# A change to a kernel

A Trainium2 kernel in Tile. Each change is traced through the code before it is run; then its result is given, and at the end why.

## The inputs

From the reference program:

~~~python
D_MODEL = 2048
BATCH = 1
SEQ = 256
DEPTH = 1
ATT_HEAD_DIM = 64
ATT_Q_HEADS = 16
ATT_KV_HEADS = 4
ATT_GROUP = ATT_Q_HEADS // ATT_KV_HEADS
WINDOW = 128
ATT_BLOCK = WINDOW
ATT_WIDTH = ATT_Q_HEADS * ATT_HEAD_DIM
KV_WIDTH = ATT_KV_HEADS * ATT_HEAD_DIM
POOL_WINDOWS = (2, 4, 8, 16)
POOL_GROUPS = len(POOL_WINDOWS)
POOL_WIDTH = D_MODEL // 2
POOL_GROUP_DIM = POOL_WIDTH // POOL_GROUPS
D_INNER = D_MODEL
SSM_HEAD_DIM = 64
SSM_HEADS = D_INNER // SSM_HEAD_DIM
SSM_GROUPS = 4
HEADS_PER_GROUP = SSM_HEADS // SSM_GROUPS
D_STATE = 128
CONV_K = 4
CHUNK = 128
CONV_CH = D_INNER + 2 * SSM_GROUPS * D_STATE
N_BRANCH = 3
D_FF = -(-8 * D_MODEL // (3 * 256)) * 256
EPS = 1e-6
IN_WIDTHS = (ATT_WIDTH, KV_WIDTH, KV_WIDTH, POOL_WIDTH, D_INNER, CONV_CH, SSM_HEADS, N_BRANCH * D_MODEL)
IN_COLS = sum(IN_WIDTHS)
kernel_name = 'hybrid_gated_swa_pool_ssd_block'
_drawn_inputs = setup_inputs
def setup_inputs(seed: int = 0) -> dict:
    key = jax.random.key(seed)
    ks = jax.random.split(key, 24)
    f32 = jnp.float32
    def nrm(k, shape, scale):
        return jax.random.normal(k, shape, f32) * scale
    dt0 = jnp.exp(jax.random.uniform(ks[6], (DEPTH, SSM_HEADS), f32, np.log(1e-3), np.log(1e-1)))
    dt_bias = dt0 + jnp.log(-jnp.expm1(-dt0))
    a_log = jnp.log(jax.random.uniform(ks[7], (DEPTH, SSM_HEADS), f32, 1.0, 16.0))
    return {
        'x': nrm(ks[0], (BATCH, SEQ, D_MODEL), 1.0),
        'ln1_w': 1.0 + nrm(ks[1], (DEPTH, D_MODEL), 0.05),
        'w_in': nrm(ks[2], (DEPTH, D_MODEL, IN_COLS), D_MODEL ** -0.5),
        'attn_sink': nrm(ks[3], (DEPTH, ATT_Q_HEADS), 0.5),
        'conv_w': nrm(ks[4], (DEPTH, CONV_K, CONV_CH), CONV_K ** -0.5),
        'conv_b': nrm(ks[5], (DEPTH, CONV_CH), 0.02),
        'dt_bias': dt_bias,
        'a_log': a_log,
        'd_skip': 1.0 + nrm(ks[8], (DEPTH, SSM_HEADS), 0.1),
        'ssm_norm_w': 1.0 + nrm(ks[9], (DEPTH, D_INNER), 0.05),
        'pool_w': nrm(ks[10], (DEPTH, POOL_GROUPS, POOL_GROUP_DIM, POOL_GROUP_DIM), POOL_GROUP_DIM ** -0.5),
        'pool_scale': 1.0 + nrm(ks[11], (DEPTH, POOL_WIDTH), 0.1),
        'w_attn_br': nrm(ks[12], (DEPTH, ATT_WIDTH, D_MODEL), ATT_WIDTH ** -0.5),
        'w_pool_br': nrm(ks[13], (DEPTH, POOL_WIDTH, D_MODEL), POOL_WIDTH ** -0.5),
        'w_ssm_br': nrm(ks[14], (DEPTH, D_INNER, D_MODEL), D_INNER ** -0.5),
        'w_out': nrm(ks[15], (DEPTH, D_MODEL, D_MODEL), D_MODEL ** -0.5),
        'ln2_w': 1.0 + nrm(ks[16], (DEPTH, D_MODEL), 0.05),
        'w_gate_up': nrm(ks[17], (DEPTH, D_MODEL, 2 * D_FF), D_MODEL ** -0.5),
        'w_down': nrm(ks[18], (DEPTH, D_FF, D_MODEL), D_FF ** -0.5),
        'final_w': 1.0 + nrm(ks[19], (D_MODEL,), 0.05),
    }
def setup_inputs(seed=0):
    import zlib
    import numpy as np
    out = dict(_drawn_inputs(seed))
    spreads = {}
    factors = {'attn_sink': 8.0, 'conv_b': 4.188}
    for name, (base, spread) in spreads.items():
        noise = np.random.default_rng([zlib.crc32(name.encode()), seed]).standard_normal(out[name].shape)
        drawn = base * np.exp(spread * noise) if base else spread * noise
        out[name] = __import__('jax').numpy.asarray(drawn.astype(out[name].dtype))
    for name, factor in factors.items():
        out[name] = (out[name] * factor).astype(out[name].dtype)
    return out
~~~

## The kernel

This version passes the check below. Parts that the changes do not touch are left out, as marked.

~~~python
from collections import deque
from contextlib import ExitStack
import numpy as np
import concourse.bass as bass
import concourse.tile as tile
from concourse import mybir
from concourse._compat import with_exitstack
F32 = mybir.dt.float32
F32R = mybir.dt.float32r
AF = mybir.ActivationFunctionType
ALU = mybir.AluOpType
AX = mybir.AxisListType
P = 128
D = 2048
SEQ = 256
T = SEQ // P
EPS = 1e-6
KD = D // P
HD = 64
KVH = 4
QG = 4
C_Q = 0
C_K = 1024
C_V = 1280
C_U = 1536
C_Z = 2560
C_XBC = 4608
C_DT = 7680
C_G = 7712
NB = 512
POOL_WINDOWS = (2, 4, 8, 16)
PADW = 16
SSM_HEADS = 32
GROUPS = 4
HPG = 8
DFF = 5632
FB = DFF // NB
SHARE = 1.4 / 1024
FF_PARTS = (range(0, 4), range(4, 8), range(8, FB))
NEG = -1e30
K_LE = 0
K_GT = 128
K_MC = 256
K_MP = 384
K_IV = 512
K_N = K_IV + 4 * PADW
def constants():
    c = np.zeros((P, K_N), np.float32)
    r = np.arange(P)
    c[:, K_LE:K_LE + P] = r[:, None] <= r[None, :]
    c[:, K_GT:K_GT + P] = r[:, None] > r[None, :]
    c[:, K_MC:K_MC + P] = np.where(r[None, :] > r[:, None], 0.0, NEG)
    c[:, K_MP:K_MP + P] = np.where(r[None, :] <= r[:, None], 0.0, NEG)
    for g, w in enumerate(POOL_WINDOWS):
        n = np.minimum(np.arange(PADW) + 1, w).astype(np.float32)
        c[:, K_IV + g * PADW:K_IV + (g + 1) * PADW] = np.float32(1.0) / n
    return np.concatenate([np.eye(P, dtype=np.float32), c], axis=1)
@with_exitstack
def hybrid_block(ctx: ExitStack, tc: tile.TileContext, ins, out):
    nc = tc.nc
    pe, dve, act, pool, sp = nc.tensor, nc.vector, nc.scalar, nc.gpsimd, nc.sync
    const = ctx.enter_context(tc.tile_pool(name="const", bufs=1))
    wpool = ctx.enter_context(tc.tile_pool(name="wpool", bufs=1))
    work = ctx.enter_context(tc.tile_pool(name="work", bufs=1))
    small = ctx.enter_context(tc.tile_pool(name="small", bufs=1))
    dram = ctx.enter_context(tc.tile_pool(name="dram", bufs=1, space=bass.MemoryType.DRAM))
    early_pool = ExitStack()
    early = early_pool.enter_context(tc.tile_pool(name="early", bufs=1))
    ps_acc = ctx.enter_context(tc.tile_pool(name="ps_acc", bufs=4, space=bass.MemoryType.PSUM))
    ps_tr = ctx.enter_context(tc.tile_pool(name="ps_tr", bufs=2, space=bass.MemoryType.PSUM))
    ps_sm = ctx.enter_context(tc.tile_pool(name="ps_sm", bufs=2, space=bass.MemoryType.PSUM))
    def k4(shape, dt=F32, name="k4"):
        return work.tile([P, *shape], dt, tag="k4", name=name, bufs=22)
    def k2(shape, dt=F32, name="k2", tag="k2", bufs=6):
        return work.tile([P, *shape], dt, tag=tag, name=name, bufs=bufs)
    def k1(shape, dt=F32, name="k1", tag="k1", bufs=6):
        return early.tile([P, *shape], dt, tag=tag, name=name, bufs=bufs)
    def tiny(shape, name, bufs=2):
        return small.tile([P, *shape], F32, tag=name, name=name, bufs=bufs)
    def acc():
        return ps_acc.tile([P, NB], F32, tag="acc", name="acc")
    def tr():
        return ps_tr.tile([P, NB], F32, tag="tr", name="tr")
    def sm():
        return ps_sm.tile([P, NB], F32, tag="sm", name="sm")
    def bc(ap, shape):
        while ap.ndim < len(shape):
            ap = ap.unsqueeze(ap.ndim)
        return ap.broadcast_to(shape)
    tasks = deque()
    spare = [0.0]
    def later(fn, cost=0.0):
        tasks.append((fn, cost))
    def pause(cost):
        tasks.append((lambda: None, cost))
    def side(share):
        spare[0] = min(spare[0] + share, 4.0)
        if tasks and spare[0] > 0:
            fn, cost = tasks.popleft()
            spare[0] -= cost
            fn()
    def finish_tasks():
        while tasks:
            tasks.popleft()[0]()
        spare[0] = 0.0
    def split(src, hi, lo, scale=None):
        if scale is None:
            a = act.copy(hi, src)
            b = dve.tensor_tensor(lo, src, hi.bitcast(F32), ALU.subtract)
        else:
            a = act.activation(hi, src, AF.Copy, scale=scale)
            b = dve.scalar_tensor_tensor(lo, src, scale, hi.bitcast(F32), ALU.mult, ALU.subtract)
        return a.ins, b.ins
    def weights(loads, shape, pieces=2):
        raw = wpool.tile([P, *shape], F32, tag="raw", name="raw", bufs=3)
        for to, src in loads:
            sp.dma_start(to(raw), src)
        n, cols = shape
        parts = []
        for h in range(pieces):
            a, b = h * (n // pieces), (h + 1) * (n // pieces)
            hi = wpool.tile([P, b - a, cols], F32R, tag="whi", name="whi", bufs=5)
            lo = wpool.tile([P, b - a, cols], F32R, tag="wlo", name="wlo", bufs=5)
            split(raw[:, a:b], hi, lo)
            parts.append((a, b, hi, lo))
        return parts
    def rows(w, k0, n, c0, cols):
        return w[k0 * P:(k0 + n) * P, c0:c0 + cols].rearrange("(k p) c -> p k c", p=P)
    def turned(w, k0, n, c0, cols):
        return [
            (b, w[(k0 + b) * P:(k0 + b + 4) * P, c0:c0 + cols].rearrange("(p k) c -> p k c", k=4))
            for b in range(0, n, 4)
        ]
    def turned_loads(w, k0, c0, cols):
        return lambda i, n: [
            ((lambda r, b=b: r[:, b:b + 4, :]), src) for b, src in turned(w, k0 + i, n, c0, cols)
        ]
    class Pairs:
        def __init__(self, n, name):
            self.t = [k4([2, 2, SEQ], F32R, name) for _ in range(n // 2)]
        def need(self, k):
            pass
        def both(self, k):
            return self.t[k // 2][:, k % 2].rearrange("p a s -> p (a s)")
        def hi(self, k):
            return self.t[k // 2][:, k % 2, 0, :]
        def lo(self, k):
            return self.t[k // 2][:, k % 2, 1, :]
    class Parts:
        def __init__(self, n, name):
            self.waiting = set()
            self.t = [
                (k4([4, SEQ], F32R, f"{name}_hi"), k4([4, SEQ], F32R, f"{name}_lo")) for _ in range(n // 4)
            ]
        def need(self, k):
            while k // 4 in self.waiting:
                tasks.popleft()[0]()
        def hi(self, k):
            return self.t[k // 4][0][:, k % 4, :]
        def lo(self, k):
            return self.t[k // 4][1][:, k % 4, :]
        def two(self, k):
            hi, lo = self.t[k // 4]
            return hi[:, k % 4:k % 4 + 2, :], lo[:, k % 4:k % 4 + 2, :]
    def three(o, xh, xl, yh, yl, first, last):
        pe.matmul(o, lhsT=xh, rhs=yh, start=first, stop=False)
        pe.matmul(o, lhsT=xh, rhs=yl, start=False, stop=False)
        pe.matmul(o, lhsT=xl, rhs=yh, start=False, stop=last)
    def tokens_block(a, nk, loads_of, cols, accs=None):
        accs = accs or [acc() for _ in range(T)]
        step = 8 if cols <= 256 else 4
        for i in range(0, nk, step):
            n = min(step, nk - i)
            a.need(i)
            pieces = weights(loads_of(i, n), [n, cols])
            for s, e, hi, lo in pieces:
                for t in range(T):
                    tok = slice(t * P, (t + 1) * P)
                    for j in range(e - s):
                        k = i + s + j
                        three(
                            accs[t][:, :cols], a.hi(k)[:, tok], a.lo(k)[:, tok], hi[:, j, :], lo[:, j, :],
                            k == 0, k == nk - 1,
                        )
                side((e - s) * cols * SHARE)
        return accs
    def plain_loads(w, k0, c0, cols):
        return lambda i, n: [(lambda r: r[:, :, :], rows(w, k0 + i, n, c0, cols))]
    def block_forms(a, pairs):
        out = {}
        def forms_of(p):
            y = k2([2, T, P], F32, "fy")
            for k in range(2):
                dve.tensor_tensor(
                    y[:, k].rearrange("p t s -> p (t s)"),
                    a.hi(2 * p + k).bitcast(F32), a.lo(2 * p + k).bitcast(F32), ALU.add,
                )
            f = k2([4, P], F32, "ff4")
            dve.tensor_tensor(f[:, 1], y[:, 0, 1], y[:, 1, 1], ALU.subtract)
            dve.tensor_tensor(f[:, 2], f[:, 1], y[:, 0, 0], ALU.subtract)
            dve.tensor_tensor(f[:, 0], f[:, 2], y[:, 1, 0], ALU.add)
            dve.tensor_tensor(f[:, 3], y[:, 0, 0], y[:, 0, 1], ALU.subtract)
            t = late.tile([P, 2, 4, P], F32R, tag="forms", name="forms", bufs=4)
            split(f, t[:, 0], t[:, 1])
            out[p] = t
        for p in pairs:
            later(lambda p=p: forms_of(p), 3.0)
        return out
    def block_loads(w, k, cols, moved):
        k0 = k // 4 * 4
        return [
            (
                (lambda r, j=j: r[:, 2 * j:2 * j + 2, :]),
                turned(w, k0, 4, c, NB)[0][1][:, k - k0:k - k0 + 2, :] if moved else rows(w, k, 2, c, NB),
            )
            for j, c in enumerate(cols)
        ]
    def block_weights(loads):
        raw = late.tile([P, 4, NB], F32, tag="sraw", name="sraw", bufs=1)
        for to, src in loads:
            sp.dma_start(to(raw), src)
        vu = late.tile([P, 2, NB], F32, tag="vu", name="vu", bufs=1)
        out = []
        def part(src):
            hi = wpool.tile([P, 2, NB], F32R, tag="whi", name="whi", bufs=5)
            lo = wpool.tile([P, 2, NB], F32R, tag="wlo", name="wlo", bufs=5)
            split(src, hi, lo)
            out.extend((hi[:, i], lo[:, i]) for i in range(2))
        part(raw[:, 0:2])
        dve.tensor_tensor(vu, raw[:, 0::3], raw[:, 2:3].broadcast_to([P, 2, NB]), ALU.add)
        part(vu)
        dve.tensor_tensor(raw[:, 2], vu[:, 0], raw[:, 3], ALU.add)
        dve.tensor_tensor(raw[:, 0], raw[:, 2], raw[:, 1], ALU.add)
        part(raw[:, 0::2])
        hi = late.tile([P, NB], F32R, tag="shi", name="shi", bufs=2)
        lo = late.tile([P, NB], F32R, tag="slo", name="slo", bufs=2)
        split(raw[:, 3], hi, lo)
        out.append((hi, lo))
        return out
    def two_blocks(a, forms, w, k0, cols, nk, moved=True):
        if forms is None:
            q2, q4, q3, q8 = tr(), tr(), sm(), sm()
            seven, s1, u2, u3, s5 = [], None, None, None, None
        else:
            q1, q7, q5, q6 = tr(), tr(), sm(), sm()
            q2, q4, q3, q8 = acc(), acc(), acc(), acc()
            seven = [0, 1]
        plain = list(range(len(seven), nk // 2))
        share = len(plain) // max(len(seven), 1)
        order = [] if seven else plain
        for i, p in enumerate(seven):
            order += [p] + plain[i * share:(i + 1) * share]
        for p in order:
            ka, kb = 2 * p, 2 * p + 1
            a.need(ka)
            if p in seven:
                while p not in forms:
                    tasks.popleft()[0]()
                f = forms[p]
                b11, b21, v, u, z, w_, b22 = block_weights(block_loads(w, k0 + ka, cols, moved))
                first, last = p == seven[0], p == seven[-1]
                tok = [slice(t * P, (t + 1) * P) for t in range(T)]
                def form(i):
                    return f[:, 0, i], f[:, 1, i]
                def tile_(k, t):
                    return a.hi(k)[:, tok[t]], a.lo(k)[:, tok[t]]
                for q, x, y, ends in (
                    (q1, tile_(ka, 0), b11, True),
                    (q7, form(3), u, True),
                    (q5, form(1), v, True),
                    (q6, form(2), w_, True),
                    (q2, tile_(kb, 0), b21, False),
                    (q4, tile_(kb, 1), z, False),
                    (q3, form(0), b22, False),
                ):
                    three(q, *x, *y, first, last and ends)
                if last:
                    s1, u2, u3, s5 = (k2([NB], F32, n) for n in ("s1", "u2", "u3", "s5"))
                    act.copy(s1, q1)
                    dve.tensor_tensor(u2, q6, s1, ALU.add)
                    dve.tensor_tensor(u3, q7, u2, ALU.add)
                    dve.tensor_tensor(s5, q5, u2, ALU.subtract)
                    dve.tensor_tensor(u2, q5, u3, ALU.subtract)
            else:
                for j, (_, _, hi, lo) in enumerate(weights(block_loads(w, k0 + ka, cols, moved), [4, NB])):
                    for t in range(T):
                        q = ((q2, q4), (q3, q8))[j][t]
                        for k in range(2):
                            xh, xl = a.hi(ka + k)[:, t * P:(t + 1) * P], a.lo(ka + k)[:, t * P:(t + 1) * P]
                            three(
                                q, xh, xl, hi[:, k], lo[:, k],
                                (q is q8 or not seven) and p == plain[0] and k == 0, p == plain[-1] and k == 1,
                            )
                    side(0.9 * 1024 * SHARE)
        return ((q2, s1), (q4, u3)), ((q3, s5), (q8, u2))
    def channels_piece(accs, a, k0, hi, lo):
        for j in range(hi.shape[1]):
            k = k0 + j
            for c in range(2):
                cols = slice(c * P, (c + 1) * P)
                pe.matmul(accs[c], lhsT=hi[:, j, cols], rhs=a.both(k), start=k == 0, stop=False)
                pe.matmul(accs[c][:, :SEQ], lhsT=lo[:, j, cols], rhs=a.hi(k), start=False, stop=k == KD - 1)
    def channels_sums(accs):
        sums = []
        for a_ in accs:
            s_ = k1([SEQ], F32, "cs", "cs", 3)
            act.copy(s_, a_[:, SEQ:])
            dve.tensor_tensor(s_, a_[:, :SEQ], s_, ALU.add)
            sums.append(s_)
        return sums
    def channels_block(a, loads_of):
        accs = [acc() for _ in range(2)]
        for i in range(0, KD, 8):
            for s, e, hi, lo in weights(loads_of(i), [8, 256]):
                channels_piece(accs, a, i + s, hi, lo)
                side((e - s) * 256 * SHARE)
        return channels_sums(accs)
    def plain_loads_c(w, c0):
        return lambda i: [(lambda r: r[:, :, :], rows(w, i, 8, c0, 256))]
    w_in = ins["w_in"][0]
    x_in = ins["x"][0].rearrange("(t p) c -> p t c", p=P)
    ones = const.tile([P, P], F32, name="ones")
    pool.memset(ones, 1.0)
    def keep_warm(n):
        p = sm()
        for _ in range(n):
            pe.matmul(p[:, :P], lhsT=ones, rhs=ones, start=True, stop=True)
    keep_warm(9)
    ident = const.tile([P, P], F32, name="ident")
    cst = early.tile([P, K_N], F32, name="cst")
# ... lines 331 to 333 left out
    VEC = {}
# ... lines 335 to 338 left out
    def vec_load(name):
        a, n = VEC[name]
        pool.dma_start(vec[a:a + n, 0, :], ins[name][0].rearrange("(a c) -> a c", c=P))
    act.dma_start(ident, ins["cst"][:, :P])
    ln1 = k2([P], F32, "ln1")
    act.dma_start(ln1[:KD, :], ins["ln1_w"][0].rearrange("(a c) -> a c", c=P))
    act.activation(tiny([1], "junk1"), ones[:, :1], AF.Square)
    vecs = const.tile([P, n_vec + 96], F32, name="vecs")
    vt = sm()
    ln1c = const.tile([P, KD], F32, name="ln1c")
    pe.transpose(vt[:, :KD], ln1[:KD, :], ident[:KD, :KD])
    dve.tensor_copy(ln1c, vt[:, :KD])
    def vcol(name, i):
        return vecs[:, VEC[name][0] + i:VEC[name][0] + i + 1]
    def convw(tap, i):
        c = n_vec + tap * 24 + i
        return vecs[:, c:c + 1]
    def rsqrt(ss, n, shape, name, more=EPS):
        v = tiny(shape, f"{name}_v", 1)
        r = tiny(shape, f"{name}_r", 1)
        q = tiny(shape, f"{name}_q", 1)
        dve.tensor_scalar(v, ss, 1.0 / n, more, ALU.mult, ALU.add)
        act.activation(r, v, AF.Sqrt)
        dve.reciprocal(r, r)
        dve.scalar_tensor_tensor(q, r, -0.5, r, ALU.mult, ALU.mult)
        dve.tensor_tensor(q, q, v, ALU.mult)
        dve.scalar_tensor_tensor(r, q, 1.5, r, ALU.add, ALU.mult)
        return r
    def transposed(block, k0, dst, scale=None):
        for kk in range(0, 4, 2):
            p = tr().rearrange("p (k s) -> p k s", k=2)
            for k in range(2):
                for t in range(T):
                    pe.transpose(
                        p[:, k, t * P:(t + 1) * P], block[:, t, (kk + k) * P:(kk + k + 1) * P], ident
                    )
            if scale is None:
                hi, lo = dst.two(k0 + kk)
                last = split(p, hi, lo)
            else:
                for k in range(2):
                    kt = k0 + kk + k
                    last = split(p[:, k, :], dst.hi(kt), dst.lo(kt), scale(kt))
        return last
    def turn(block, k0, dst, scale=None, queue=sp):
        mid = k4([4, T, P], F32, "mid")
        dst.waiting.add(k0 // 4)
        def move():
            for i in range(4):
                for j in range(4):
                    queue.dma_start(mid[32 * j:32 * j + 32, i], block[32 * i:32 * i + 32, :, j * P:(j + 1) * P])
        def parts():
            tt = k4([4, SEQ], F32, "tt")
            for t in range(T):
                dve.transpose(
                    tt.rearrange("p k (t i s) -> p t i k s", t=T, i=4)[:, t],
                    mid[:, :, t].rearrange("p i (c k) -> p i k c", k=4),
                )
            if scale is None:
                hi, lo = dst.t[k0 // 4]
                split(tt, hi, lo)
            else:
                for k in range(4):
                    split(tt[:, k, :], dst.hi(k0 + k), dst.lo(k0 + k), scale(k0 + k))
            dst.waiting.discard(k0 // 4)
        later(move)
        pause(5.0 if queue is sp else 7.0)
        later(parts, 3.8)
    h = Pairs(KD, "h")
    ss1 = tiny([T, 4], "ss1", 1)
    h_last = []
    def h_chunk(j):
        h_last[:] = transposed(xs4[j], 4 * j, h, lambda k: ln1c[:, k:k + 1])
    def x_squares(j):
        for t in range(T):
            junk = k2([NB], F32, "junk")
            if t:
                act.activation(junk, xs4[j][:, t, :], AF.Square, accum_out=ss1[:, t, j:j + 1])
            else:
                dve.scalar_tensor_tensor(
                    junk, xs4[j][:, t, :], 1.0, xs4[j][:, t, :], ALU.mult, ALU.mult, accum_out=ss1[:, t, j:j + 1]
                )
    le = cst[:, K_LE:K_LE + P]
    heads = const.tile([P, 3, SSM_HEADS], F32, name="heads")
    sink = const.tile([P, 16], F32, name="sink")
    nsink = const.tile([P, 16], F32, name="nsink")
    upto = const.tile([P, T, SSM_HEADS], F32, name="upto")
    upto_rows = dram.tile([T, SSM_HEADS, P], F32, name="upto_rows")
    rst = const.tile([P, SEQ], F32, name="rst")
    for name in VEC:
        vec_load(name)
    pool.dma_start(vec[:96, 1, :], ins["conv_w"][0].rearrange("k (a c) -> (k a) c", c=P))
    for i, name in enumerate(("dt_bias", "a_log", "d_skip")):
        pool.dma_start(heads[:, i, :], ins[name][0].partition_broadcast(P))
    pool.dma_start(sink, ins["attn_sink"][0].partition_broadcast(P))
    pool.dma_start(cst, ins["cst"][:, P:])
    norms = const.tile([P, 2, KD], F32, name="norms")
    for i, name in enumerate(("ssm_norm_w", "ln2_w")):
        pool.dma_start(
            norms[:, i].rearrange("p (b k) -> p b k", k=4),
            ins[name][0].rearrange("(b p k) -> p b k", p=P, k=4),
        )
    def vdt_loads(i, n):
        return [
            (lambda r: r[:, :, 0:256], rows(w_in, i, n, C_V, 256)),
            (lambda r: r[:, :, 256:288], rows(w_in, i, n, C_DT, 32)),
        ]
    vdt, kb = [acc() for _ in range(T)], [sm() for _ in range(2)]
    def vdt_piece(i, n):
        for s, e, hi, lo in weights(vdt_loads(i, n), [n, 288]):
            for t in range(T):
                tok = slice(t * P, (t + 1) * P)
                for j in range(e - s):
                    k = i + s + j
                    three(
                        vdt[t][:, :288], h.hi(k)[:, tok], h.lo(k)[:, tok], hi[:, j, :], lo[:, j, :],
                        k == 0, k == KD - 1,
                    )
    def k_piece(i):
        for s, e, hi, lo in weights([(lambda r: r[:, :, :], rows(w_in, i, 4, C_K, 256))], [4, 256], 1):
            channels_piece(kb, h, i, hi, lo)
    with tc.manual_schedule(engines={sp.engine}):
        sp.dma_start(xs4[0][:, :, :256], x_in[:, :, 0:256])
        sp.dma_start(xs4[0][:, :, 256:], x_in[:, :, 256:NB])
        h_chunk(0)
        keep_warm(4)
        vdt_piece(0, 2)
        vdt_piece(2, 2)
        for j in range(4):
# ... lines 468 to 470 left out
            if j < 3:
                sp.dma_start(xs4[j + 1], x_in[:, :, (j + 1) * NB:(j + 2) * NB])
                h_chunk(j + 1)
                vdt_piece(4 * (j + 1), 4)
# ... lines 475 to 478 left out
    for t in range(T):
        dve.tensor_scalar(diag[:, t, :], ident, rstd1[:, t:t + 1], None, ALU.mult)
    rp = tr()
    pe.matmul(rp[:, :SEQ], lhsT=ones, rhs=diag.rearrange("p a b -> p (a b)"), start=True, stop=True)
    dve.tensor_copy(rst, rp[:, :SEQ])
    v = early.tile([P, T, 256], F32, tag="v", name="v", bufs=1)
    dt_in = tiny([T, SSM_HEADS], "dt_in", 1)
    for t, a in enumerate(vdt):
        act.mul(v[:, t, :], a[:, 0:256], rstd1[:, t:t + 1])
        dve.scalar_tensor_tensor(
# ... lines 489 to 494 left out
    def times():
# ... lines 496 to 501 left out
        with tc.issue_after(first.ins):
            ea = const.tile([P, SSM_HEADS], F32, name="ea")
            act.activation(ea, heads[:, 1, :], AF.Exp)
        dve.tensor_scalar(s_, e_, 2.0, None, ALU.add)
        dve.reciprocal(s_, s_)
        dve.tensor_tensor(s_, s_, e_, ALU.mult)
# ... lines 508 to 510 left out
        for m in range(top - 4, 0, -2):
            dve.tensor_tensor(pl, pl, s2, ALU.mult)
            dve.tensor_scalar(pl, pl, 2.0 / m, None, ALU.add)
        dve.tensor_tensor(pl, pl, s_, ALU.mult)
        done = dve.scalar_tensor_tensor(dt, dt_in, 0.0, pl, ALU.max, ALU.add)
        dve.scalar_tensor_tensor(dta, dt, -1.0, ea.unsqueeze(1).broadcast_to([P, *hs]), ALU.mult, ALU.mult)
        with tc.issue_after(done.ins):
            dve.tensor_scalar(nsink, sink, -1.0, None, ALU.mult)
    def times_sums():
# ... lines 520 to 535 left out
    def vec_turn():
        vt2 = sm()
        pe.transpose(vt2[:, :n_vec], vec[:n_vec, 0, :], ident[:n_vec, :n_vec])
        pe.transpose(vt2[:, P:P + 96], vec[:96, 1, :], ident[:96, :96])
        dve.tensor_copy(vecs[:, :n_vec], vt2[:, :n_vec])
        dve.tensor_copy(vecs[:, n_vec:], vt2[:, P:P + 96])
# ... lines 542 to 559 left out
    def att_scores(j):
        for n in range(T):
# ... lines 562 to 564 left out
            S = k4([QG, w], F32, "S")
# ... lines 566 to 599 left out
    def att_turn(j, n):
        for s in range(n + 1):
            p = tr()
            for i in range(QG):
                pe.transpose(p[:, i * P:(i + 1) * P], att_s[j, n][:, i, s * P:(s + 1) * P], ident)
            pt = k2([QG, P], F32, "pt")
            (act.copy if s else dve.tensor_copy)(pt.rearrange("p a b -> p (a b)"), p)
            att_p[j, n, s] = pt.rearrange("p (i two) q -> p two i q", two=2)
# ... lines 608 to 626 left out
        later(lambda j=j: (att_turn(j, 0), att_turn(j, 1)), 1.2)
        later(lambda j=j: att_values(j), 0.6)
    done = [0]
    def note():
        done[0] = 1
    later(note)
    def conv(a, ci, dst):
        x = k1([SEQ], F32, "cx", "cv", 4)
        c = k1([SEQ], F32, "cv", "cv", 4)
        dve.tensor_tensor(x, a[:, :SEQ], rst, ALU.mult)
        act.activation(c, x, AF.Identity, scale=convw(3, ci), bias=vcol("conv_b", ci))
        for tap in (2, 1, 0):
            d = 3 - tap
            dve.scalar_tensor_tensor(
                c[:, d:], x[:, :SEQ - d], convw(tap, ci), c[:, d:], ALU.mult, ALU.add
            )
        act.activation(dst, c, AF.Silu)
    BT, CT = [], []
# ... lines 645 to 650 left out
    def mix_rows(g):
        for c in range(T):
            mt = mix[c, g] = k4([HPG, P], F32, "mt")
            pool.dma_start(
                mt.rearrange("p a b -> p (a b)"),
                upto_rows[c, g * HPG:(g + 1) * HPG, :].rearrange("h l -> (h l)").partition_broadcast(P),
            )
    def mix_decays(c, g):
        mt = mix[c, g]
        for i in range(HPG):
            k = g * HPG + i
            act.activation(mt[:, i, :], mt[:, i, :], AF.Relu, scale=-1.0, bias=upto[:, c, k:k + 1])
        act.activation(mt, mt, AF.Exp, scale=-1.0)
    def mix_product(c, g):
        tok = slice(c * P, (c + 1) * P)
        p = sm()
        pe.matmul(p[:, :P], lhsT=BT[g][:, tok], rhs=CT[g][:, tok], start=True, stop=True)
        cb = k1([P], F32, "cb", "cb", 2)
        dve.tensor_tensor(cb, p[:, :P], le, ALU.mult)
        mt = mix[c, g]
        dve.tensor_tensor(mt, mt, cb.unsqueeze(1).broadcast_to([P, HPG, P]), ALU.mult)
    bnat = early.tile([P, GROUPS, P], F32, tag="bnat", name="bnat", bufs=1)
    def b_turn():
        p = tr()
        for g in range(GROUPS):
            pe.transpose(p[:, g * P:(g + 1) * P], BT[g][:, :P], ident)
        act.copy(bnat.rearrange("p a b -> p (a b)"), p)
# ... lines 678 to 680 left out
    def heads_of(ap):
        return ap.rearrange("p (h d) -> p h d", h=HPG)
    def ssd_turn(g, xT, rows_):
        src = xT.rearrange("p k (c j t) -> p c k j t", c=T, j=4)
        to = ys[g].rearrange("p c (k i s) -> p c k i s", k=4, i=4)
        for i in rows_:
            for j in range(4):
                dve.transpose(to[32 * j:32 * j + 32, :, :, i, :], src[32 * i:32 * i + 32, :, :, j, :])
    def ssd_x(c, g):
        yv = heads_of(ys[g][:, c, :])
        xdt = xdts[c, g] = k2([HPG, HD], F32, "xdt")
        dve.tensor_tensor(xdt, yv, bc(dt[:, c, g * HPG:(g + 1) * HPG], hv), ALU.mult)
        pool.tensor_tensor(yv, yv, bc(heads[:, 2, g * HPG:(g + 1) * HPG], hv), ALU.mult)
    def ssd_diag(c, g):
        p = sm()
        xdt, mt = xdts[c, g], mix[c, g]
        for i in range(HPG):
            pe.matmul(p[:, i * HD:(i + 1) * HD], lhsT=mt[:, i, :], rhs=xdt[:, i, :], start=True, stop=True)
        dve.tensor_tensor(ys[g][:, c, :], p, ys[g][:, c, :], ALU.add)
        if c == 0:
            dve.tensor_tensor(xdt, xdt, bc(dec[:, 1, g * HPG:(g + 1) * HPG], hv), ALU.mult)
    def ssd_state(g):
        p = sm()
        pe.matmul(p, lhsT=bnat[:, g, :], rhs=xdts[0, g].rearrange("p a b -> p (a b)"), start=True, stop=True)
        st = sts[g] = k2([NB], F32, "st")
        act.copy(st, p)
    def ssd_off(g):
        p = sm()
        pe.matmul(p, lhsT=CT[g][:, P:], rhs=sts[g], start=True, stop=True)
        off = k2([HPG, HD], F32, "off")
        dve.tensor_tensor(off, heads_of(p), bc(dec[:, 0, g * HPG:(g + 1) * HPG], hv), ALU.mult)
        yv = heads_of(ys[g][:, 1, :])
        pool.tensor_tensor(yv, yv, off, ALU.add)
    later(b_turn)
    for g in range(GROUPS):
        xT = k4([4, SEQ], F32, "xT")
        for b in range(2):
            for c, a in enumerate(channels_block(h, plain_loads_c(w_in, C_XBC + 512 * g + 256 * b))):
                conv(a, 4 * g + 2 * b + c, xT[:, 2 * b + c, :])
            spare[0] -= 3.4
        def start(g=g, xT=xT):
            ys.append(k4([T, NB], F32, "y"))
            ssd_turn(g, xT, (0, 1))
        later(lambda g=g: mix_rows(g))
        later(start, 2.7)
        later(lambda g=g: mix_decays(0, g))
        later(lambda g=g, xT=xT: ssd_turn(g, xT, (2, 3)), 2.7)
        later(lambda g=g: mix_product(0, g), 1.4)
        later(lambda g=g: (mix_decays(1, g), ssd_x(0, g)), 0.6)
        later(lambda g=g: (mix_product(1, g), ssd_x(1, g)), 2.0)
        later(lambda g=g: ssd_diag(0, g), 1.2)
        later(lambda g=g: (ssd_diag(1, g), ssd_state(g)), 0.6)
        later(lambda g=g: ssd_off(g), 0.6)
    m4 = []
    def gate(br, j):
        sg = k4([T, NB], F32, "sg")
        for t, a in enumerate(tokens_block(h, KD, plain_loads(w_in, 0, C_G + br * D + j * NB, NB), NB)):
            act.activation(sg[:, t, :], a, AF.Sigmoid, scale=rstd1[:, t:t + 1])
        return sg
    def two_gates(br, j):
        c0 = C_G + br * D + j * NB
        return [gate_of(sums) for sums in two_blocks(h, h_forms, w_in, 0, (c0, c0 + NB), KD, False)]
    def gate_of(sums):
        sg = k4([T, NB], F32, "sg")
        for t, (q, more) in enumerate(sums):
            dve.tensor_tensor(more, q, more, ALU.add)
            act.activation(sg[:, t, :], more, AF.Sigmoid, scale=rstd1[:, t:t + 1])
        return sg
    def branch(br, j, a_parts, w, sg, banks=None):
        if br == 0:
            m4.append(k4([T, NB], F32, "m"))
        nk = w.shape[0] // P
        for t, a in enumerate(tokens_block(a_parts, nk, plain_loads(w, 0, j * NB, NB), NB, banks)):
            if br == 0:
                dve.tensor_tensor(m4[j][:, t, :], a, sg[:, t, :], ALU.mult)
            else:
                dve.tensor_tensor(sg[:, t, :], a, sg[:, t, :], ALU.mult)
                pool.tensor_tensor(m4[j][:, t, :], m4[j][:, t, :], sg[:, t, :], ALU.add)
    def two_branches(j, sgs):
        for n, sums in enumerate(two_blocks(ssm, s_forms[0], ins["w_ssm_br"][0], 0, (j * NB, (j + 1) * NB), KD)):
            for t, (q, more) in enumerate(sums):
                dve.tensor_tensor(more, q, more, ALU.add)
                dve.tensor_tensor(more, more, sgs[n][:, t, :], ALU.mult)
                dve.tensor_tensor(m4[j + n][:, t, :], m4[j + n][:, t, :], more, ALU.add)
    for j in range(4):
        sg = gate(0, j)
        while not done[0]:
            tasks.popleft()[0]()
        branch(0, j, att, ins["w_attn_br"][0], sg)
    finish_tasks()
    po = Parts(8, "po")
    def pool_mix(pair):
        pw = ins["pool_w"][0].rearrange("g (c p) d -> p (g c) d", p=P)
        g0 = pair[0][0]
        w2 = weights([(lambda r: r[:, :, :], pw[:, 2 * g0:2 * g0 + 4])], [4, 256])
        for (g, mhi, mlo), (_, _, wh, wl) in zip(pair, w2):
            p = sm().rearrange("p (k s) -> p k s", k=2)
            for d in range(2):
                cols = slice(d * P, (d + 1) * P)
                for c in range(2):
                    three(p[:, d, :], wh[:, c, cols], wl[:, c, cols], mhi[:, c, :], mlo[:, c, :], c == 0, c == 1)
            for d in range(2):
                k = 2 * g + d
                split(p[:, d, :], po.hi(k), po.lo(k), vcol("pool_scale", k))
    pair = []
    for g, win in enumerate(POOL_WINDOWS):
        U = k4([2, PADW + SEQ], F32, "U")
        pool.memset(U[:, :, :PADW], 0.0)
        for c, a in enumerate(channels_block(h, plain_loads_c(w_in, C_U + 256 * g))):
            dve.tensor_tensor(U[:, c, PADW:], a[:, :SEQ], rst, ALU.mult)
        src, sh = U, 1
        while sh < win:
            s = k4([2, PADW + SEQ], F32, "Us")
            lo_ = 2 * sh - 1
            pool.tensor_tensor(s[:, :, lo_:], src[:, :, lo_:], src[:, :, lo_ - sh:PADW + SEQ - sh], ALU.add)
            src, sh = s, 2 * sh
        mx = k2([2, SEQ], F32, "mx")
        sv = src[:, :, PADW:]
        dve.scalar_tensor_tensor(mx, sv, 1.0 / win, U[:, :, PADW:], ALU.mult, ALU.subtract)
        fx = tiny([2, PADW], "fx")
        iv = cst[:, K_IV + g * PADW:K_IV + (g + 1) * PADW].unsqueeze(1).broadcast_to([P, 2, PADW])
        dve.tensor_tensor(fx, sv[:, :, :PADW], iv, ALU.mult)
        dve.tensor_tensor(mx[:, :, :PADW], fx, U[:, :, PADW:2 * PADW], ALU.subtract)
        hi, lo = k2([2, SEQ], F32R, "mx_hi"), k2([2, SEQ], F32R, "mx_lo")
        split(mx, hi, lo)
        pair.append((g, hi, lo))
        if g % 2:
            pause(9.0)
            later(lambda pair=pair: pool_mix(pair), 2.4)
            pair = []
    sg = gate(1, 0)
    finish_tasks()
    early_pool.close()
    late = ctx.enter_context(tc.tile_pool(name="late", bufs=1))
    h_forms = block_forms(h, (0, 1))
    branch(1, 0, po, ins["w_pool_br"][0], sg)
    sgs = two_gates(1, 1)
    branch(1, 1, po, ins["w_pool_br"][0], sgs[0], [tr(), tr()])
    branch(1, 2, po, ins["w_pool_br"][0], sgs[1], [sm(), sm()])
    ssg = tiny([T, GROUPS], "ssg", 1)
    ssm = Parts(KD, "ssm")
    s_forms = []
    def gated(g, accs, in_place=False):
        for t, a in enumerate(accs):
            sz = a if in_place else k2([NB], F32, "sz")
            act.activation(sz, a, AF.Silu, scale=rstd1[:, t:t + 1])
            dve.tensor_tensor(ys[g][:, t, :], ys[g][:, t, :], sz, ALU.mult)
            junk = k2([NB], F32, "junk")
            act.activation(junk, ys[g][:, t, :], AF.Square, accum_out=ssg[:, t, g:g + 1])
        def finish():
            rstd = rsqrt(ssg[:, :, g], NB, [T], "rsg")
            for t in range(T):
                dve.tensor_scalar(ys[g][:, t, :], ys[g][:, t, :], rstd[:, t:t + 1], None, ALU.mult)
        later(finish, 1.5)
        turn(ys[g], 4 * g, ssm, lambda k: norms[:, 0, k:k + 1], pool)
        if g == 0:
            s_forms.append(block_forms(ssm, (0, 1)))
    both = two_blocks(h, h_forms, w_in, 0, (C_G + D + 3 * NB, C_Z), KD, False)
    sg = gate_of(both[0])
    for q, more in both[1]:
        dve.tensor_tensor(more, q, more, ALU.add)
    gated(0, [more for _, more in both[1]], True)
    branch(1, 3, po, ins["w_pool_br"][0], sg, [tr(), tr()])
    for g in range(1, GROUPS):
        gated(g, tokens_block(h, KD, plain_loads(w_in, 0, C_Z + g * NB, NB), NB))
    sgs = two_gates(2, 0)
    finish_tasks()
    two_branches(0, sgs)
    sgs = two_gates(2, 2)
    mp = Parts(KD, "mp")
    for j in range(2):
        turn(m4[j], 4 * j, mp, queue=pool)
    two_branches(2, sgs)
    for j in range(2, 4):
        turn(m4[j], 4 * j, mp, queue=pool)
    x2 = []
    for j in range(4):
        xj = k4([T, NB], F32, "x2")
        pool.dma_start(xj, x_in[:, :, j * NB:(j + 1) * NB])
        x2.append(xj)
    ss2 = tiny([T, 4], "ss2", 1)
    x2p = Parts(KD, "x2p")
    forms = []
    def residual(j, accs):
        for t, a in enumerate(accs):
            dve.tensor_tensor(x2[j][:, t, :], a, x2[j][:, t, :], ALU.add)
            junk = k2([NB], F32, "junk")
            act.activation(junk, x2[j][:, t, :], AF.Square, accum_out=ss2[:, t, j:j + 1])
        turn(x2[j], 4 * j, x2p, lambda k: norms[:, 1, k:k + 1], pool)
        if j == 0:
            forms.append(block_forms(x2p, (0, 1)))
    w_out = ins["w_out"][0]
    for n, sums in enumerate(two_blocks(mp, None, w_out, 0, (0, NB), KD)):
        residual(n, [q for q, _ in sums])
    for j in range(2, 4):
        residual(j, tokens_block(mp, KD, turned_loads(w_out, 0, j * NB, NB), NB))
    ssum2 = tiny([T], "ssum2", 1)
    dve.tensor_reduce(ssum2, ss2, AX.X, ALU.add)
    rstd2 = rsqrt(ssum2, D, [T], "rs2")
    wgu, wd = ins["w_gate_up"][0], ins["w_down"][0]
    fw = []
    ss3 = tiny([T, 4], "ss3", 1)
    def down(j, c0, cols, i, accs):
        for t, a in enumerate(accs):
            x_ = x2[j][:, t, c0:c0 + cols]
            dve.tensor_tensor(x_, a[:, :cols], x_, ALU.add)
            if i is not None:
                junk = k2([cols], F32, "junk")
                act.activation(junk, x_, AF.Square, accum_out=ss3[:, t, i:i + 1])
                for c in range(c0, c0 + cols, 256):
                    dve.tensor_tensor(
                        x2[j][:, t, c:c + 256], x2[j][:, t, c:c + 256], fw[(j * NB + c) // 256], ALU.mult
                    )
    for some in FF_PARTS:
        f = Parts(4 * len(some), "f")
        for i, b in enumerate(some):
            a_ = k4([T, NB], F32, "ff")
            gates, ups = two_blocks(x2p, forms[0], wgu, 0, (b * NB, DFF + b * NB), KD)
            for t, (q, more) in enumerate(gates):
                dve.tensor_tensor(more, q, more, ALU.add)
                act.activation(a_[:, t, :], more, AF.Silu, scale=rstd2[:, t:t + 1])
            if b == FB - 1:
                act.activation(tiny([1], "junk1"), a_[:, 1, :1], AF.Square)
                act.activation(tiny([1], "junk1"), rstd2[:, :1], AF.Sqrt)
            for t, (q, more) in enumerate(ups):
                dve.tensor_tensor(more, q, more, ALU.add)
                dve.scalar_tensor_tensor(
                    a_[:, t, :], more, rstd2[:, t:t + 1], a_[:, t, :], ALU.mult, ALU.mult
                )
            turn(a_, 4 * i, f)
            if i == 0:
                f_forms = block_forms(f, (0, 1))
        k0, nk = 4 * some[0], 4 * len(some)
        last = some[-1] == FB - 1
        if last:
            for i in range(2):
                fw4 = k4([4, 256], F32, "fw")
                sp.dma_start(
                    fw4.rearrange("p a c -> p (a c)"),
                    ins["final_w"][i * 1024:(i + 1) * 1024].partition_broadcast(P),
                )
                fw.extend(fw4[:, c, :] for c in range(4))
        for j in (0,) if last else (0, 2):
            sums = two_blocks(f, f_forms, wd, k0, (j * NB, (j + 1) * NB), nk)
            for n in range(2):
                for q, more in sums[n]:
                    dve.tensor_tensor(more, q, more, ALU.add)
            for n in range(2):
                down(j + n, 0, NB, j + n if last else None, [more for _, more in sums[n]])
    down(2, 0, NB, 2, tokens_block(f, nk, turned_loads(wd, k0, 2 * NB, NB), NB, [tr(), tr()]))
    down(3, 0, 256, 3, tokens_block(f, nk, turned_loads(wd, k0, 3 * NB, 256), 256, [sm(), sm()]))
    wl = []
    for i in range(0, nk, 8):
        n = min(8, nk - i)
        raw = wpool.tile([P, n, 256], F32, tag="raw", name="raw", bufs=3)
        for b, src in turned(wd, k0 + i, n, 3 * NB + 256, 256):
            sp.dma_start(raw[:, b:b + 4, :], src)
        for b in range(0, n, 4):
            hi, lo = k4([4, 256], F32R, "wl_hi"), k4([4, 256], F32R, "wl_lo")
            split(raw[:, b:b + 4], hi, lo)
            wl.append((hi, lo))
    part = tiny([T], "part", 1)
    dve.tensor_reduce(part, ss3, AX.X, ALU.add)
    dve.tensor_scalar(part, part, 1.0 / D, EPS, ALU.mult, ALU.add)
    halves = tiny([T], "halves", 1)
    dve.tensor_scalar(halves, part, -0.5, None, ALU.mult)
    out_v = out[0].rearrange("(t p) c -> p t c", p=P)
    for t in range(T):
        tok = slice(t * P, (t + 1) * P)
        o = acc()[:, :256]
        for k in range(nk):
            hi, lo = wl[k // 4]
            three(o, f.hi(k)[:, tok], f.lo(k)[:, tok], hi[:, k % 4, :], lo[:, k % 4, :], k == 0, k == nk - 1)
        x_ = x2[3][:, t, 256:]
        dve.tensor_tensor(x_, o, x_, ALU.add)
        junk = k2([256], F32, "junk")
        ss = tiny([1], "ss_last")
        dve.scalar_tensor_tensor(junk, x_, 1.0, x_, ALU.mult, ALU.mult, accum_out=ss)
        rstd, more = tiny([1], "rs3_r"), part[:, t:t + 1]
# ... lines 960 to 976 left out
_INS = [
# ... lines 978 to 981 left out
def kernel(**inputs):
# ... lines 983 to 988 left out
    for name, a in given.items():
        arrays[f"in_{name}_dram"] = a
        aps[name] = nc.dram_tensor(f"in_{name}_dram", a.shape, mybir.dt.from_np(a.dtype), kind="ExternalInput").ap()
    out = nc.dram_tensor("out_0_dram", (1, SEQ, D), F32, kind="ExternalOutput").ap()
# ... lines 993 to 997 left out
~~~

## The check

Each version is built for the chip and then run in the instruction-level simulator with its race detector on. The run must end, and the outputs must be finite and agree with the reference within bounds. A version can fail by a data race, a semaphore race, a deadlock, NaN or inf, wrong values, a read of memory that it has not written, or a refusal by the build. The simulator fills memory that was never written with NaN and refuses most reads of bytes that still belong to an earlier tile. Tile gives a tile its slot at its first write; tiles of one tag take their slots in the order in which the code first writes them, while other ready work may be reordered; a deadlock over slots is found when the kernel is built.

## Change 1, to the kernel above

~~~diff
--- before.py
+++ after.py
@@ -88,17 +88,21 @@
             ap = ap.unsqueeze(ap.ndim)
         return ap.broadcast_to(shape)
     tasks = deque()
-    spare = [0.0]
-    def later(fn, cost=0.0):
-        tasks.append((fn, cost))
+    spare, pieces = [0.0], [0]
+    def later(fn, cost=0.0, ready=None):
+        tasks.append((fn, cost, ready))
     def pause(cost):
-        tasks.append((lambda: None, cost))
+        later(lambda: None, cost)
     def side(share):
+        pieces[0] += 1
         spare[0] = min(spare[0] + share, 4.0)
-        if tasks and spare[0] > 0:
-            fn, cost = tasks.popleft()
-            spare[0] -= cost
-            fn()
+        if spare[0] > 0:
+            for i, (fn, cost, ready) in enumerate(tasks):
+                if ready is None or ready():
+                    del tasks[i]
+                    spare[0] -= cost
+                    fn()
+                    return
     def finish_tasks():
         while tasks:
             tasks.popleft()[0]()
@@ -137,6 +141,7 @@
         ]
     class Pairs:
         def __init__(self, n, name):
+            self.waiting = set()
             self.t = [k4([2, 2, SEQ], F32R, name) for _ in range(n // 2)]
         def need(self, k):
             pass
@@ -204,7 +209,7 @@
             split(f, t[:, 0], t[:, 1])
             out[p] = t
         for p in pairs:
-            later(lambda p=p: forms_of(p), 3.0)
+            later(lambda p=p: forms_of(p), 3.0, lambda p=p: p // 2 not in a.waiting)
         return out
     def block_loads(w, k, cols, moved):
         k0 = k // 4 * 4
@@ -237,14 +242,13 @@
         split(raw[:, 3], hi, lo)
         out.append((hi, lo))
         return out
-    def two_blocks(a, forms, w, k0, cols, nk, moved=True):
+    def two_blocks(a, forms, w, k0, cols, nk, moved=True, seven=(0, 1)):
         if forms is None:
             q2, q4, q3, q8 = tr(), tr(), sm(), sm()
             seven, s1, u2, u3, s5 = [], None, None, None, None
         else:
             q1, q7, q5, q6 = tr(), tr(), sm(), sm()
             q2, q4, q3, q8 = acc(), acc(), acc(), acc()
-            seven = [0, 1]
         plain = list(range(len(seven), nk // 2))
         share = len(plain) // max(len(seven), 1)
         order = [] if seven else plain
@@ -383,7 +387,9 @@
     def turn(block, k0, dst, scale=None, queue=sp):
         mid = k4([4, T, P], F32, "mid")
         dst.waiting.add(k0 // 4)
+        moved = []
         def move():
+            moved.append(pieces[0])
             for i in range(4):
                 for j in range(4):
                     queue.dma_start(mid[32 * j:32 * j + 32, i], block[32 * i:32 * i + 32, :, j * P:(j + 1) * P])
@@ -402,8 +408,7 @@
                     split(tt[:, k, :], dst.hi(k0 + k), dst.lo(k0 + k), scale(k0 + k))
             dst.waiting.discard(k0 // 4)
         later(move)
-        pause(5.0 if queue is sp else 7.0)
-        later(parts, 3.8)
+        later(parts, 3.8, lambda: moved and pieces[0] - moved[0] >= (5 if queue is sp else 7))
     h = Pairs(KD, "h")
     ss1 = tiny([T, 4], "ss1", 1)
     h_last = []
@@ -813,10 +818,15 @@
     early_pool.close()
     late = ctx.enter_context(tc.tile_pool(name="late", bufs=1))
     h_forms = block_forms(h, (0, 1))
+    po_forms = block_forms(po, (0,))
     branch(1, 0, po, ins["w_pool_br"][0], sg)
     sgs = two_gates(1, 1)
-    branch(1, 1, po, ins["w_pool_br"][0], sgs[0], [tr(), tr()])
-    branch(1, 2, po, ins["w_pool_br"][0], sgs[1], [sm(), sm()])
+    w_po = ins["w_pool_br"][0]
+    for n, sums in enumerate(two_blocks(po, po_forms, w_po, 0, (NB, 2 * NB), 8, False, (0,))):
+        for t, (q, more) in enumerate(sums):
+            dve.tensor_tensor(more, q, more, ALU.add)
+            dve.tensor_tensor(more, more, sgs[n][:, t, :], ALU.mult)
+            pool.tensor_tensor(m4[1 + n][:, t, :], m4[1 + n][:, t, :], more, ALU.add)
     ssg = tiny([T, GROUPS], "ssg", 1)
     ssm = Parts(KD, "ssm")
     s_forms = []
@@ -844,7 +854,6 @@
     for g in range(1, GROUPS):
         gated(g, tokens_block(h, KD, plain_loads(w_in, 0, C_Z + g * NB, NB), NB))
     sgs = two_gates(2, 0)
-    finish_tasks()
     two_branches(0, sgs)
     sgs = two_gates(2, 2)
     mp = Parts(KD, "mp")
~~~

### Trace

1. The hunks, in order.
   - `tasks` entries become triples with a `ready`; `side` counts `pieces[0]` and runs the first ready task, so tasks can overtake one another.
   - `Pairs` gains `waiting`.
   - `block_forms` tasks get a readiness test on `a.waiting`.
   - `two_blocks` takes `seven=(0, 1)` as a parameter.
   - `turn` drops its pause: `parts` waits for 5 (sp) or 7 (pool) pieces after `move`. It touches tag `k4` (22 slots) through `mid`, `tt` and the destination tiles.
   - `po_forms` is new (tag `forms`, 4 slots). Pool-branch blocks 1 and 2 now go through `two_blocks` with `seven=(0,)` and width 8, using 4 `acc`, 2 `tr`, 2 `sm` and 4 `k2` tiles.
   - `finish_tasks()` before `two_branches(0, sgs)` is removed.

2. Queue plumbing. `finish_tasks`, `Parts.need` and the `while p not in forms` loop use `tasks.popleft()[0]()`, which works on triples. `del tasks[i]` while enumerating is followed by `return`, so the iterator is not advanced again. `tokens_block` and `weights` use a name `pieces`, but as a local and a parameter; `side` and `turn` see the list. In `moved and pieces[0] - moved[0] >= ...`, an empty list is false.

3. Can a task overtake its producer? `finish` and `move` carry no `ready`, and each stands ahead of its own `parts`; `side` cannot skip them. `parts` can be passed by the next block's `finish` and `move`, which touch another `ys[g]` and another `mid`. Forms tasks need group `p // 2`, which is 0 for p = 0, 1. `dst.waiting.discard(k0 // 4)` runs at the end of `parts`, so forms follow it. A forced `popleft` goes front to back, and `parts` precedes the forms in the deque. The order holds on every path.

4. `two_blocks` with `seven=(0,)`, `nk=8`: `plain = [1, 2, 3]`, `share = 3`, `order = [0, 1, 2, 3]`. At p=0, `first` and `last` are both true: q1, q7, q5, q6 get start and stop; q2, q4, q3 get start without stop. q8 starts at `q is q8 ... p == plain[0] and k == 0`. All four stop at p=3, k=1. One group per bank is open, so no `first_mm` clears another's bits, the hazard the Trainium skill's PSUM page describes.
   - The default `(0, 1)` gives plain 2..7 and order 0,2,3,4,1,5,6,7, as with the old list. With `forms is None`, `seven = []` overrides it.

5. The operands of the new branch. `moved=False` selects `rows(w, k, 2, c, NB)`, the natural row order that `plain_loads` used; `po` is indexed k = 2g+d in the same order. Columns NB and 2·NB match `two_gates(1, 1)`, whose c0 is `C_G + D + NB`. `sgs[n]` goes into `m4[1 + n]`, and sums run over t as (q2, s1), (q4, u3). The add reading `q` has one PSUM input on VectorE; the `pool.tensor_tensor` reads `m4` and `more`, both SBUF, so GpSimd stays out of PSUM. All `m4` tiles were written in the br == 0 loop, and `po` was finished by `finish_tasks()` before `early_pool.close()`. Each value has a writer before its first read.

6. PSUM and `k2` slots. The four `acc` banks of `two_gates(1, 1)` are read by `gate_of` before the new call writes; `tr` and `sm` are read at that call's `last`. `k2` has 6: s1, u2, u3, s5 make 4, and forms need `fy` and `ff4`, 6 at most. During the pool call no forms task is left, as step 8 shows.

7. Does tag `forms` run out? h takes 2, po 1, then ssm 2: five tiles for 4 slots. `po_forms` is last read at p=0 of the pool call, which precedes `gated(0)` where the ssm forms are queued. Slots come from a free pool, so the fifth takes po's slot. Round-robin reuse would land on a live h tile, but it would also break the base kernel, where the second FF part's forms would land on x2p's live ones. Later, x2p 2 plus f 2 make 4.

8. The serious question: `k4` has 22 slots, and tasks now move in time. Live at the pool branch: h 8, m4 4, ys 4, po 4 = 20, plus two gates = 22. If the last ssm `parts` ran after the gates of `two_gates(2, 0)`, the count would be h 8 + m4 4 + ssm 6 + sgs 2 + tt 1 + hi 1 = 22, and the first write of `lo` would need a 23rd while `tt` is still being read: a deadlock. So the timing must be run by hand.
   - `spare` starts at 0. Branch (1,0), pieces 1–4 at 1.4: h form 0 at piece 1 (−1.6), h form 1 at piece 3 (−1.8), then −0.4.
   - `two_gates(1, 1)`, 12 pieces at 1.26: po form at piece 5, after which spare climbs to 4.0. Pieces reach 16; the pool call makes 22; `both` makes 34.
   - Branch (1,3), pieces 35–38: `finish` 0 at 35, `move` 0 at 36. Live at the move: 20 + sg + mid = 22, which fits. `parts` 0 is not ready before 43, so no `tt` is written while po is live.

9. Onward, 8 pieces per z block.
   - Pieces 39–46: `parts` 0 at 43 (spare 0.2), ssm form 0 at 44 (−1.4), form 1 at 45 or 46; either way spare ends at −1.6.
   - Pieces 47–54: `finish` 1 at 48, `move` 1 at 49, ready at 56.
   - Pieces 55–62: `finish` 2 at 55, overtaking `parts` 1; `parts` 1 at 56 (0.1); `move` 2 at 57, ready at 64. Live at 56: h 8, m4 4, ssm 2, ys 2, mid, tt = 18.
   - `two_gates(2, 0)`, pieces 63–74: `finish` 3 at 63, `parts` 2 at 64 (−0.04), `move` 3 at 65, `parts` 3 ready at 72 with spare at 4, so it runs there. At 72: 8 + 4 + 6 + mid + tt = 20, then hi and lo with `mid` freed, 21.
   - Both gate tiles are first written in `gate_of`, after piece 74: h 8 + m4 4 + ssm 8 + 2 = 22. It fits, and the queue is empty, so the removed `finish_tasks()` would have had nothing to run but the reset of `spare`.

10. Later `k4` peaks. `two_branches(2)`: h is gone; ssm 8, m4 3, sgs 2, two mids, tt and a destination pair give about 18. Output projection: x2 4 + mp 8 + x2p up to 4 + mid + tt = 18, plus a pair. FF: x2 4 + x2p 8 + f 6 + mid + tt = 20, then 21 with the last f pair and `mid` freed. An early `move` of a `ys`, `m4` or `ff` tile exchanges one block tile for one `mid`, and one of `x2`, which stays live, adds a `mid`; either way overtaking adds only a passing tile. None reaches 23.

11. Of the left-out code, `att_scores`, `att_values`, `times` and `times_sums` run before these turns; the printed early tasks have no `ready`, so `side` takes them from the front as before. `branch(0, ...)` loads with plain rows, hence att is not turned.

12. Weighing. The arithmetic of the single-pair call, its PSUM flags and its operands close. The riskiest new access is the first write of the last ssm `lo` tile under 22 `k4` slots; it is closed by `later(parts, 3.8, lambda: moved and pieces[0] - moved[0] >= ...)`, which fires at piece 72 of 74, before the gates take their slots. The margin is two pieces, and some doubt stays with hidden `k4` tiles and the accuracy of one more fast product. The forecast is that the version passes.

Verdict before the run: it passes the check (chance of passing: 84 in 100).

### Result

The version passed the check. It also gave the right result on a Trainium2 chip.

## Why change 1 passed

A near version deadlocked:

~~~text
DeadlockException: Deadlock detected!
Tile ssm_lo_5074 (needed by I-6449, InstTensorScalarPtr from kernel.py::112) is waiting for a slot of tag 'k4' of pool 'work' (bufs=22); all of that tag's slots are held by h_110, h_111, h_112, h_113, h_114, h_115, h_116, h_117, m_2864, m_3188, m_3492, m_3706, sg_6435, sg_6440, ssm_hi_5067, ssm_hi_5069, ssm_hi_5071, ssm_hi_5073, ssm_lo_5068, ssm_lo_5070, ssm_lo_5072, tt_6445.
Tile sraw_6940 (needed by I-6941, InstDMACopy from kernel.py::221) is waiting for a slot of tag 'sraw' (without tag= or offset=, a tile's tag is its name) of pool 'late' (bufs=1); all of that tag's slots are held by sraw_6791.
[cut]
~~~

From that version to this one (the hunks that bear on the fault; 2 others are left out):

~~~diff
--- before.py
+++ after.py
@@ -89,15 +89,19 @@
         return ap.broadcast_to(shape)
     tasks = deque()
-    spare = [0.0]
-    def later(fn, cost=0.0):
-        tasks.append((fn, cost))
+    spare, pieces = [0.0], [0]
+    def later(fn, cost=0.0, ready=None):
+        tasks.append((fn, cost, ready))
     def pause(cost):
-        tasks.append((lambda: None, cost))
+        later(lambda: None, cost)
     def side(share):
+        pieces[0] += 1
         spare[0] = min(spare[0] + share, 4.0)
-        if tasks and spare[0] > 0:
-            fn, cost = tasks.popleft()
-            spare[0] -= cost
-            fn()
+        if spare[0] > 0:
+            for i, (fn, cost, ready) in enumerate(tasks):
+                if ready is None or ready():
+                    del tasks[i]
+                    spare[0] -= cost
+                    fn()
+                    return
     def finish_tasks():
         while tasks:
@@ -383,5 +388,7 @@
         mid = k4([4, T, P], F32, "mid")
         dst.waiting.add(k0 // 4)
+        moved = []
         def move():
+            moved.append(pieces[0])
             for i in range(4):
                 for j in range(4):
@@ -402,6 +409,5 @@
             dst.waiting.discard(k0 // 4)
         later(move)
-        pause(5.0 if queue is sp else 7.0)
-        later(parts, 3.8)
+        later(parts, 3.8, lambda: moved and pieces[0] - moved[0] >= (5 if queue is sp else 7))
     h = Pairs(KD, "h")
     ss1 = tiny([T, 4], "ss1", 1)
@@ -846,12 +852,7 @@
     gated(0, [more for _, more in both[1]], True)
     branch(1, 3, po, ins["w_pool_br"][0], sg, [tr(), tr()])
-    both = two_blocks(h, h_forms, w_in, 0, (C_Z + NB, C_Z + 2 * NB), KD, False, (0,))
-    for n, sums in enumerate(both):
-        for q, more in sums:
-            dve.tensor_tensor(more, q, more, ALU.add)
-        gated(1 + n, [more for _, more in sums], True)
-    gated(3, tokens_block(h, KD, plain_loads(w_in, 0, C_Z + 3 * NB, NB), NB, [tr(), tr()]))
+    for g in range(1, GROUPS):
+        gated(g, tokens_block(h, KD, plain_loads(w_in, 0, C_Z + g * NB, NB), NB))
     sgs = two_gates(2, 0)
-    finish_tasks()
     two_branches(0, sgs)
     sgs = two_gates(2, 2)
~~~

The riskiest spot is the first write of the last `ssm` `lo` tile, under the 22 `k4` slots. Once the gates of `two_gates(2, 0)` exist, live tiles are `h` 8, `m4` 4, `sg` 2, six finished `ssm` tiles, `tt` and the new `hi`: 22. The gates are freed only by `two_branches(0, sgs)`, which needs `ssm`, so `lo` would wait for ever.

The near version's message lists exactly those 22 holders, with `tt_6445` after `sg_6435` and `sg_6440`. There z blocks 1 and 2 were fused, so `gated` 1 and 2 entered the queue together. Starting at the spare cap, at most 4 + 11.2 + 15.12 = 30.32 was earned (the cap discards some) against 24.6 + 8.5 = 33.1 ahead of the last `parts`; `finish_tasks()` then ran it after the gates.

Here `for g in range(1, GROUPS)` queues each block after its own eight pieces. `later(parts, 3.8, lambda: moved and ...)` counts pieces since the move and lets the next `finish` and `move` overtake. The last move falls at piece 65 and its `parts` at 72; the gates are first written after 74. The unfused loop is decisive: by count (not run), readiness tests with the fused call would still be late.

The trace in hindsight. The forecast was right. Steps 8 and 9 decided it. Step 8's hypothetical count, "h 8 + m4 4 + ssm 6 + sgs 2 + tt 1 + hi 1 = 22", is the near version's holder list. Recounting the spare values of step 9 gives the same pieces: `parts` at 43, 56, 64 and 72, with the queue empty at 74. Step 12 credits the readiness test alone; the unfused z loop carries the result as well, by a count that is not run. Step 11 rested on left-out lines. The result settles the doubts over hidden `k4` tiles and over the accuracy of the added fast product.

To carry over. When a change alters when queued work runs around a pool whose slots are all counted, replay the queue piece by piece and count the live tiles of that tag at the last deferred write, before the next consumer's tiles take slots.
